# A change to a kernel

A Trainium2 kernel in raw Bass. Each change is traced through the code before it is run; then its result is given, and at the end why.

## The inputs

From the reference program:

~~~python
D_MODEL = 1024
BATCH = 1
SEQ = 512
DEPTH = 1
DEC_BATCH = 8
DEC_SEQ = 4
PAST_LEN = 4096
PAGE_SIZE = 128
HEAD_DIM = D_MODEL // 16
NSA_HEADS = 6
NSA_KV_HEADS = 2
NSA_GROUP = NSA_HEADS // NSA_KV_HEADS
NSA_WIDTH = NSA_HEADS * HEAD_DIM
NSA_KV_WIDTH = NSA_KV_HEADS * HEAD_DIM
CMP_BLOCK = 32
CMP_STRIDE = 16
CMP_HIDDEN = 2 * HEAD_DIM
SLC_BLOCK = 64
SLC_TOP = 8
NSA_WINDOW = 512
FORCE_SCORE = 1.0e4
DIL_PAIRS = ((128, 1), (512, 4), (2048, 16))
DIL_HEADS_PER_PAIR = 2
DIL_HEADS = DIL_HEADS_PER_PAIR * len(DIL_PAIRS)
DIL_WIDTH = DIL_HEADS * HEAD_DIM
POOL_WINDOWS = (2, 4, 8, 16)
POOL_WIDTH = D_MODEL // 4
POOL_GROUP_WIDTH = POOL_WIDTH // len(POOL_WINDOWS)
POOL_BUF = max(POOL_WINDOWS) - 1
MIX_WIDTH = NSA_WIDTH + DIL_WIDTH + POOL_WIDTH
IN_SPLITS = (NSA_WIDTH, 6 * NSA_KV_WIDTH, 3 * NSA_HEADS, 3 * DIL_WIDTH, POOL_WIDTH)
IN_COLS = sum(IN_SPLITS)
D_FF = 2816
Q_BLOCK = 128
NORM_EPS = 1e-6
SCALE = HEAD_DIM ** -0.5
~~~

The reference program's inputs, by name, type and shape:

~~~text
x_prompt: float32 [1, 512, 1024]
x_sample: float32 [8, 4, 1024]
cache_cmp_kv: float32 [1, 320, 128, 2, 2, 64]
cache_slc_kv: float32 [1, 320, 128, 2, 2, 64]
cache_win_kv: float32 [1, 8, 512, 2, 2, 64]
cache_dil0_kv: float32 [1, 8, 128, 2, 2, 64]
cache_dil1_kv: float32 [1, 8, 512, 2, 2, 64]
cache_dil2_kv: float32 [1, 8, 2048, 2, 2, 64]
state_pool: float32 [1, 8, 15, 256]
page_table: int32 [8, 32]
w_in: float32 [1, 1024, 2578]
w_out: float32 [1, 1024, 1024]
norm_gain: float32 [1, 3, 1024]
qk_gain: float32 [1, 6, 64]
ffn_in: float32 [1, 2, 1024, 5632]
ffn_out: float32 [1, 2, 2816, 1024]
cmp_w1: float32 [1, 2, 2048, 128]
cmp_b1: float32 [1, 2, 128]
cmp_w2: float32 [1, 2, 128, 64]
pool_w: float32 [1, 4, 64, 64]
pool_scale: float32 [1, 256]
~~~

## The kernel

This version passes the check below. Parts that the changes do not touch are left out, as marked.

~~~python
from contextlib import ExitStack
import numpy as np
import concourse.bass as bass
from concourse import mybir
F32 = mybir.dt.float32
F32R = mybir.dt.float32r
I32 = mybir.dt.int32
U32 = mybir.dt.uint32
ALU = mybir.AluOpType
ACT = mybir.ActivationFunctionType
AX = mybir.AxisListType
P = 128
D = 1024
KD = D // P
TP, NB, TS = 512, 8, 4
NS = NB * TS
T = TP + NS
HALF = T // 2
QT_TILES = TP // P
PAGE, PAST = 128, 4096
NPG = PAST // PAGE
HD = 64
FF = 2816
FCH = FF // P
BCH = FCH // 2
COLS = 2578
SLOT = BCH * P
RING = 4
# ... lines 29 to 38 left out
SCALE = HD ** -0.5
# ... lines 40 to 45 left out
IT_SLC, IT_WIN, IT_QB, IT_KB, IT_U, ITEMS = 3, 4, 5, 8, 11, 13
def const_layout():
    at, out = 0, {}
# ... lines 49 to 59 left out
CL, CN = const_layout()
def constants():
    c = np.zeros((P, CN), np.float32)
    def put(name, a):
        at, rows, n = CL[name]
        c[:rows, at:at + n] = a.reshape(rows, n)
# ... lines 66 to 75 left out
    seen = (np.arange(32)[None, None, :] * 16 + 31 <= pos) & (np.arange(32) < 31)[None, None, :]
# ... lines 77 to 92 left out
    last = np.zeros((P, 1))
# ... lines 94 to 107 left out
    for half in range(2):
        s[half * 16 + np.arange(P) // 8, half, np.arange(P)] = 1.0
    return s.reshape(NPG, 2 * P)
def build(nc, I, O):
    ctx = ExitStack()
    with ctx:
# ... lines 114 to 116 left out
        def sem(name):
            return ctx.enter_context(nc.semaphore(name))
# ... lines 119 to 123 left out
        place, at = {}, base
# ... lines 125 to 127 left out
        def put(name, shape, region, off=0, dt=F32):
            return nc.alloc_sbuf_tensor_at(name, shape, dt, offset=place[region] + 4 * off)
        XT = put("XT", [P, KD, T], "XT")
        HN = put("HN", [P, KD * T], "H")
        HNH = put("HNH", [P, KD, T], "H", dt=F32R)
        BIG = put("BIG", [P, 5 * COLS], "BIG")
        HIDH = put("HIDH", [P, BCH, T], "BIG", dt=F32R)
        HIDL = put("HIDL", [P, BCH, T], "BIG", BCH * T, dt=F32R)
        WR = put("WR", [P, 2 * RING * SLOT], "WR")
        WLO = put("WLO", [P, RING, SLOT], "WR", dt=F32R)
        WHI = put("WHI", [P, RING, SLOT], "WR", RING * SLOT, dt=F32R)
        QTR = put("QTR", [P, 11 * TP], "QTR")
        HNL = put("HNL", [P, KD, T], "QTR", dt=F32R)
        CKT = put("CKT", [P, NB, 256], "CKT")
        CV = put("CV", [P, NB, 2, P], "CV")
# ... lines 143 to 147 left out
        B1 = sb("B1", [P, 2])
        W2 = sb("W2", [P, 2, HD])
# ... lines 150 to 163 left out
        QN = sb("QN", [P, 11, NS])
# ... lines 165 to 168 left out
        PS = ctx.enter_context(nc.psum_tensor("PS", [P, 8, 512], F32))
# ... lines 170 to 173 left out
        QT = QTR[:, :].rearrange("p (m t) -> p m t", m=11)
        RAW = WR[:, 0:RING * SLOT].rearrange("p (s n) -> p s n", s=RING)
        HNF = QTR[:, 0:KD * T].rearrange("p (k t) -> p k t", k=KD)
        HIDF = BIG[:, BCH * T:2 * BCH * T].rearrange("p (n t) -> p n t", n=BCH)
        def const(name):
            at, rows, n = CL[name]
            return CO[0:rows, at:at + n]
        ident, ones = const("ident"), const("ones")
        eps = const("eps")
        RB = GB[:, 0, :, :]
        SQ, SQA = GB[:, 0, :, :], GB[:, 1, :, :]
        ld = {n: sem("ld_" + n) for n in ("const", "cw1", "small", "x", "page", "cw1b", "pieces")}
# ... lines 186 to 192 stand in the diff
        ck_ss, ck_sq, ck_n, ck_t = sem("ck_ss"), sem("ck_sq"), sem("ck_n"), sem("ck_t")
        landed = [sem(f"ring{s}_landed") for s in range(RING)]
        w_hi, w_lo, w_used = sem("w_hi"), sem("w_lo"), sem("w_used")
        rs = [{n: sem(f"rms{r}_{n}") for n in ("sq", "sum", "root", "f", "hi", "lo")} for r in range(3)]
# ... lines 197 to 202 stand in the diff
        po = {n: sem("po_" + n) for n in ("st", "stev", "dl", "mm", "ev")}
        pa = {n: sem("pa_" + n) for n in ("s", "sev", "nb", "exp", "p", "t", "tev", "pv", "oev",
                                          "cs", "cnb", "cexp", "cp")}
        sc = {n: sem("sc_" + n) for n in ("gx", "gm", "s", "mx", "mt", "dg", "bc", "sub", "exp", "sum", "den",
                                          "im", "imt", "pv", "rows", "turn", "ix")}
        sa = {n: sem("sa_" + n) for n in ("pack", "kt", "ktev", "ks", "add", "mx", "mt", "dg", "bc", "sub", "exp", "sum", "pv",
                                          "rev", "ot", "out", "ex")}
        ld_kv = [[sem(f"ld_kv{u}_pair{g}") for g in range(4)] for u in range(3)]
        ld_wd = [sem("ld_wd0"), sem("ld_wd1")]
        wo_ev = sem("wo_ev")
        mx = {n: sem("mix_" + n) for n in ("hi", "lo")}
        y_tr, y_ev, y_out = sem("y_tr"), sem("y_ev"), sem("y_out")
        cpy = sem("state_copies")
        block = ctx.enter_context(nc.Block())
# ... lines 217 to 231 stand in the diff
        QP = VV[:, :, :].rearrange("p a b -> p (a b)")[:, 0:5 * 384].rearrange("p (t g h d) -> p t g h d", t=5, g=3, h=2)
        SQT = GB[:, :, :, :].rearrange("p a b c -> p (a b c)")
        CW1B = WR[:, 0:4096].rearrange("p (v c e) -> p v c e", v=2, c=16)
        PCS = HN[0:32, 0:4096]
        o = 8192
        UT = WR[:, o:o + 1056].rearrange("p (c t) -> p c t", c=2)
        UTS = WR[:, o + 1056:o + 1360].rearrange("p (c b t) -> p c b t", c=2, b=NB)
        PTC = WR[:, o + 1360:o + 2384].rearrange("p (v s n) -> p v s n", v=2, s=8)
        HRW = WR[0:63, 4096 + 3208:4096 + 3464]
        HIDP = WR[:, o + 2384:o + 2512].rearrange("p (q n) -> p q n", q=4)
        PST = WR[0:120, o + 2512:o + 2768]
        CKTP = WR[:, o + 2768:o + 2800]
        CVPZ = WR[:, o + 2800:o + 2928]
        CVP = CVPZ[0:31, :]
        CKP = WR[0:31, o + 2928:o + 3056]
        T1 = BIG[:, 6400:7456].rearrange("p (c t) -> p c t", c=2)
        T2 = BIG[:, 7456:8512].rearrange("p (c t) -> p c t", c=2)
        T1S = BIG[:, 8512:8816].rearrange("p (c b t) -> p c b t", c=2, b=NB)
        T2S = BIG[:, 8816:9120].rearrange("p (c b t) -> p c b t", c=2, b=NB)
        DL = BIG[:, 9120:10144].rearrange("p (c t) -> p c t", c=2)
        DLS = BIG[:, 10144:10208].rearrange("p (c b t) -> p c b t", c=2, b=NB)
        PHD = BIG[:, 10208:10240].rearrange("p (c t) -> p c t", c=2)
        CKPS = BIG[0:31, 10240:10368]
        SB = BIG[:, 0:4608].rearrange("p (u b n) -> p u b n", u=3, b=3)
# ... lines 256 to 261 stand in the diff
        CMX, CDN, CWT = SM[:, 180:186], SM[:, 186:192], SM[:, 192:198]
        MX1 = SM[:, 198:201]
        def section_end(n):
            return -(-(SECTIONS[n][0] + SECTIONS[n][1] * HD) // CG)
        def tile_rows(tt):
            return P if tt < QT_TILES else NS
        def tok(tt):
            return slice(tt * P, tt * P + tile_rows(tt))
        units = []
        s_count = 0
        for i in range(QT_TILES):
            for hq in range(6):
# ... lines 274 to 286 left out
        KV = [WR[:, 0:8192], BIG[:, 0:8192], SAR[:, 24160:32352]]
        W0, W1 = BIG[:, 8192:11520], WR[:, 8192:11264]
        KWIN = [W0[:, 0:1024], W1[:, 0:1024]]
# ... lines 290 to 295 left out
        SCO = VVf[:, 0:336]
        EXS = [VVf[:, 336:672], VVf[:, 672:1008]]
# ... lines 298 to 321 left out
        def cached(b, x):
# ... lines 323 to 327 left out
            n, kk, at = ((4, KWIN, 120), (1, KDL0, 240), (4, KDL1, 248), (4, KDL2, 280))[x - 4]
            q = QA[:, b, :] if x == 4 else QD[:, x - 5, b, :]
            R = 24 if x == 4 else 8
            return [kk[w][:, j * 256:j * 256 + P] for j in range(n)], P, q, [ps[:, at + R * j:at + R * (j + 1)]
                                                                            for j in range(n)]
        def value_tiles(b):
            w, kv, ex = b % 2, KV[b % 3], EXS[b % 2]
# ... lines 335 to 341 left out
            at = lambda t, j: t[:, j * 256 + P:(j + 1) * 256]
# ... lines 343 to 349 left out
        def windows(V, link, u, a, b_, dl, n0, n, head):
            src, dst = u, a
            for step, w in enumerate((2, 4, 8, 16)):
                sh = w // 2
                c, q = step // 2, step % 2
                a_, s_ = dst[:, c:2], src[:, c:2]
                link(V.tensor_tensor(a_[..., w - 1:n], s_[..., w - 1:n], s_[..., w - 1 - sh:n - sh], ALU.add))
                r = slice(q * HD, (q + 1) * HD)
                pw = const("pool_w")[r, c:c + 1]
                if head:
                    hd = const("pool_head")[r, c * 16:(c + 1) * 16]
                    link(V.tensor_tensor(PHD[r, c, :], dst[r, c, n0:n0 + 16], hd, ALU.mult))
                    V.tensor_tensor(dl[r, c, 0:16], PHD[r, c, :], u[r, c, n0:n0 + 16], ALU.subtract)
                    m = n0 + 16
                else:
                    m = n0
                d = dl[r, c][..., m - n0:]
                if head:
                    link(V.tensor_tensor(d, dst[r, c][..., m:n], pw.to_broadcast([HD, n - m]), ALU.mult))
                    ins = V.tensor_tensor(d, d, u[r, c][..., m:n], ALU.subtract)
                else:
                    ins = V.scalar_tensor_tensor(d, dst[r, c][..., m:n], pw, u[r, c][..., m:n], ALU.mult, ALU.subtract)
                if step < 3:
                    link(ins)
                src, dst = dst, (b_ if dst is a else a)
            return ins
        @block.sync
        def _(sp):
# ... lines 378 to 387 left out
            def chunk_loads(f, first, c, used):
                src = I["ffn_in"][0, f].rearrange("(k p) n -> p k n", p=P)
                for gs in range(2):
# ... lines 391 to 393 left out
                    dst = RAW[:, sl, 0:KD * P].rearrange("p (k n) -> p k n", k=KD)
                    sp.dma_start(dst, src[:, :, bass.ds(c * P + gs * FF, P)]).then_inc(landed[sl], 16)
            def ffn_loads(f):
                for blk in range(2):
                    L = L_FFN[f] + blk * L_BLOCK
# ... lines 399 to 415 left out
                    src = I["ffn_out"][0, f].rearrange("(k p) n -> p k n", p=P)[:, blk * BCH:(blk + 1) * BCH, :]
# ... lines 417 to 423 left out
            for c in range(NCG):
                n = min(CG, COLS - c * CG)
                for x in range(2):
                    L = L_IN + 2 * c + x
# ... lines 428 to 483 left out
            for c in range(KD):
                L = L_OUT + c
# ... lines 486 to 490 left out
            for tt in range(5):
                R = tile_rows(tt)
                sp.wait_ge(y_ev, 2 * (tt + 1))
                dst = O["y_p"][0, tt * P:(tt + 1) * P, :] if tt < 4 else O["y_s"].rearrange("b t n -> (b t) n")
# ... lines 495 to 499 left out
        def _(pool):
# ... lines 501 to 514 left out
            for name, src, w in (("dil2_s", "cache_dil2_kv", 2048), ("dil1_s", "cache_dil1_kv", 512),
                                 ("win_s", "cache_win_kv", 512), ("dil0_s", "cache_dil0_kv", 128)):
                for b in range(NB):
                    pieces.append((O[name][0, b].rearrange("t x h d -> t (x h d)")[0:w - TS, :],
                                   I[src][0, b].rearrange("t x h d -> t (x h d)")[TS:w, :], copied))
                    copied += w - TS
            pieces.append((O["pool_s"][0][:, 0:15 - TS], I["state_pool"][0][:, TS:15], copied))
            assert len(pieces) == N_COPIES
            for dst, src, before in pieces:
                pool.wait_ge(w_used, 4 + 66 * before // copied)
                pool.dma_start(dst, src).then_inc(cpy, 16)
            n_link = [0]
            def link(ins):
                n_link[0] += 1
                ins.then_inc(p_ch, 1)
                pool.wait_ge(p_ch, n_link[0])
            pool.wait_ge(po["stev"], 1)
# ... lines 532 to 538 stand in the diff
                        u = (2 * t + h) * 1024
                        row = b * 8 + h * TS + t
                        pool.indirect_dma_start(KV[b % 3][0:SEL7, u:u + 1024], None, slc_rows,
                                                bass.IndirectOffsetOnAxis(ap=IXS[:, row:row + 1], axis=0))\
                            .then_inc(ld_kv[b % 3][t], 16)
# ... lines 544 to 549 stand in the diff
            load_slc(2)
            for b in range(3, NB):
                pool.wait_ge(sa["pv"], b - 2)
                pool.wait_ge(ld_wd[(b - 1) % 2], 64 * ((b - 1) // 2 + 1))
# ... lines 554 to 559 stand in the diff
                mm = pe.matmul(PS[:, 7, s * NB:(s + 1) * NB], SELP[:, s, :], PTF[:, :], start=True, stop=True)
            mm.then_inc(ix, 1)
            pe.wait_ge(ld["x"], 48)
            for k in range(KD):
                if k >= 6:
                    pe.wait_ge(x_ev, k - 5)
                for tt in range(4):
                    pe.transpose(PS[:, k % 6, tt * P:(tt + 1) * P], XIN[:, tt, k * P:(k + 1) * P], ident)
                pe.transpose(PS[:, 6, k * NS:(k + 1) * NS], XIN[0:NS, 4, k * P:(k + 1) * P], ident[0:NS, 0:NS])\
                    .then_inc(x_tr, 1)
            def rms(r):
                if r == 0:
                    pe.wait_ge(ld["const"], 16)
                pe.wait_ge(rs[r]["sq"], 1)
                for hf in range(2):
                    mm = pe.matmul(PS[:, hf, 0:HALF], ones, SQA[:, hf, :], start=True, stop=True)
# ... lines 576 to 637 stand in the diff
                return pe.matmul(out, a[1], b[0], start=False, stop=last)
            def weights(sl, k, n, w):
                return tuple(t[:, sl, k * w + n[0]:k * w + n[1]] for t in (WHI, WLO))
            def halves(hf):
                return slice(hf * HALF, (hf + 1) * HALF)
            def ffn(f):
                pe.sem_inc(ff[f]["free"], 2)
                r = rs[2 * f]
                for blk in range(2):
                    L0 = L_FFN[f] + blk * L_BLOCK
                    e0 = blk * (BCH + KD)
                    def chunk(m, it, step):
                        L, e = L0 + 2 * m, e0 + m
                        pe.wait_ge(ff[f]["free"], it * step + (e + 1))
# ... lines 652 to 699 left out
            for c in range(NCG):
                L = L_IN + 2 * c
# ... lines 702 to 725 left out
            for m in range(ITEMS):
# ... lines 727 to 729 left out
                for tt in range(5):
                    R = tile_rows(tt)
                    src = QP[0:R, tt, m, :, :].rearrange("p h d -> p (h d)") if m < 3 else \
                        PROJ[0:R, tt, pcol[m]:pcol[m] + P]
                    dst = PS[:, 2 * (m % 4), tt * P:(tt + 1) * P] if tt < 4 else PS[:, 2 * (m % 4) + 1, 0:NS]
# ... lines 735 to 812 left out
            mm.then_inc(po["mm"], 1)
            pe.wait_ge(sc["rows"], 1)
            pe.transpose(PS[0:SEL7, 7, 0:64], ROWS.rearrange("p s r -> p (s r)"), ident[0:64, 0:64]).then_inc(sc["turn"], 1)
            pe.wait_ge(pc["n"], 1)
            pe.transpose(PS[:, 2, 0:31], CKP, ident[0:31, 0:31]).then_inc(pc["t"], 1)
            pe.wait_ge(sc["ix"], 1)
            pe.wait_ge(pc["ev2"], 1)
            pe.wait_ge(po["ev"], 4)
            pe.wait_ge(po["stev"], 1)
            def scores(u):
# ... lines 823 to 834 stand in the diff
                for x, b in enumerate(U["br"]):
# ... lines 836 to 845 stand in the diff
                if B >= 2:
                    pe.wait_ge(pa["tev"], B - 1)
                if U["nsa"] and x == 2:
                    pe.wait_ge(pa["cp"], U["i"] + 1)
                    pe.transpose(PS[:, 3 + B % 2, 0:P], SC[:, U["hq"], :], ident).then_inc(pa["t"], 1)
                    return
                pe.wait_ge(pa["p"], U["s0"] + x + 1)
                for y in range(U["i"] + 1 - U["br"][x]["j0"]):
                    mm = pe.transpose(PS[:, 3 + B % 2, y * P:(y + 1) * P], SB[:, u % 3, x, y * P:(y + 1) * P], ident)
                mm.then_inc(pa["t"], 1)
            def values(u, x):
                U = units[u]
                B = 3 * u + x
                if x == 0 and u >= 2:
                    pe.wait_ge(pa["oev"], u - 1)
                pe.wait_ge(pa["tev"], B + 1)
# ... lines 862 to 883 left out
            def keys(b, x):
# ... lines 885 to 896 left out
                if x:
                    tiles, rows, q, dst = cached(b, x - 1)
# ... lines 899 to 919 left out
            def spread(b):
# ... lines 921 to 952 left out
            for oc in range(KD):
                L = L_OUT + oc
# ... lines 955 to 958 left out
                for hf in range(2):
                    for k in range(KD):
                        if oc == 0 and hf == 0:
                            pe.wait_ge(mx["hi"], k + 1)
                            pe.wait_ge(mx["lo"], k + 1)
# ... lines 964 to 967 left out
            rms(2)
            pe.wait_ge(rs[2]["root"], 1)
            ffn(1)
            for tt in range(5):
                R = tile_rows(tt)
                for hf in range(2):
                    x = 2 * tt + hf
                    if x >= 4:
                        pe.wait_ge(y_ev, x - 3)
                    for k in range(4):
                        mm = pe.transpose(PS[0:R, x % 4, k * P:(k + 1) * P], XT[:, 4 * hf + k, tok(tt)], ident)
# ... lines 979 to 984 stand in the diff
            act.dma_start(PT8[:, :], I["page_table"]).then_inc(ld["small"], 16)
            act.dma_start(B1[:, :], I["cmp_b1"][0].rearrange("v e -> e v")).then_inc(ld["small"], 16)
            act.dma_start(W2[:, :, :], I["cmp_w2"][0].rearrange("v e d -> e v d")).then_inc(ld["small"], 16)
            for q in range(2):
                act.dma_start(PW[q * HD:(q + 1) * HD, :, :],
                              I["pool_w"][0].rearrange("(c q) i e -> q i c e", q=2)[q]).then_inc(ld["small"], 16)
            act.dma_start(PSC[:, :], I["pool_scale"][0].rearrange("(c p) -> p c", p=P)).then_inc(ld["small"], 16)
            act.wait_ge(ld["small"], SMALL)
            def lead(L, n, it=0, step=0, shift=0):
# ... lines 994 to 1035 stand in the diff
                    for k in range(KD):
                        act.wait_ge(rs[r]["f"], hf * KD + k + 1)
                        act.activation(HNH[:, k, t], HNF[:, k, t], ACT.Copy).then_inc(rs[r]["hi"], 1)
            def ffn(f, after):
                for blk in range(2):
                    L0 = L_FFN[f] + blk * L_BLOCK
                    e0 = blk * (BCH + KD)
                    def chunk(m, it, step, nxt):
                        e = e0 + m
                        lead(L0 + 2 * m + 2, nxt, it, 2 * step)
                        lead(L0 + 2 * m + 3, nxt, it, 2 * step)
                        act.wait_ge(w_used, it * (2 * step) + (L0 + 2 * m + 1))
                        act.wait_ge(ff[f]["free"], it * step + (e + 1))
                        act.activation(GB[:, e % 2, :, :], PS[:, 4 * (e % 2):4 * (e % 2) + 2, 0:HALF], ACT.Silu)\
                            .then_inc(ff[f]["silu"], 1)
                        act.wait_ge(ff[f]["mul"], it * step + (blk * BCH + m + 1))
# ... lines 1052 to 1075 left out
            for x in range(5 * NCG):
# ... lines 1077 to 1083 left out
                src = PS[0:P, x % 8, 0:n] if tt < 4 else PS[P - NS:P, x % 8, 0:n]
# ... lines 1085 to 1092 left out
            for m in range(ITEMS):
                act.wait_ge(qt_mm, m + 1)
                dst = QT[:, m, :] if m < IT_U else UT[:, m - IT_U, 16:528]
# ... lines 1096 to 1102 left out
            for kv in range(2):
                act.wait_ge(pc["tr"], kv + 1)
                for h in range(2):
                    for s in range(2):
                        src = PS[h * HD:(h + 1) * HD, kv, :].rearrange("p (s u n) -> p s u n", s=8, u=2)[:, :, s, :]
                        last = act.activation(PTC[s * HD:(s + 1) * HD, kv, :, h * 32:(h + 1) * 32], src, ACT.Copy)
# ... lines 1109 to 1125 left out
            def exps(u):
                U = units[u]
# ... lines 1128 to 1132 left out
                for x, b in enumerate(U["br"]):
                    n = (i + 1 - b["j0"]) * P
                    y = x if U["nsa"] else 0
                    last = act.activation(SB[:, u % 3, x, 0:n], SB[:, u % 3, x, 0:n], ACT.Exp,
                                          bias=NBI[:, u % 3, y:y + 1], scale=SCALE, accum_out=DEN[:, u % 3, x:x + 1])
                last.then_inc(pa["exp"], 1)
            def tevac(u):
                U = units[u]
                for x in range(3):
                    B = 3 * u + x
# ... lines 1143 to 1152 left out
            def pack(b, t):
# ... lines 1154 to 1158 left out
                for h in range(2):
                    src = KV[b % 3][0:SEL7, (2 * t + h) * 1024:(2 * t + h + 1) * 1024].rearrange("p (j c) -> p j c", j=4)
# ... lines 1161 to 1178 left out
            def rows_out(b):
                act.wait_ge(sa["pv"], b + 1)
                if b:
                    act.wait_ge(sa["ot"], b)
                act.activation(OSR, PS[0:6, 6, :], ACT.Copy).then_inc(sa["rev"], 1)
                act.activation(OWR, PS[0:24, 7, 0:P], ACT.Copy).then_inc(sa["rev"], 1)
                act.activation(ODR, PS[0:8, 7, P:4 * P], ACT.Copy).then_inc(sa["rev"], 1)
# ... lines 1186 to 1203 left out
            for k in range(KD):
                act.activation(MIXH[:, k, :], MIXT[:, k, :], ACT.Copy).then_inc(mx["hi"], 1)
# ... lines 1206 to 1210 left out
            for x in range(1, 10, 2):
                R = tile_rows(x // 2)
                act.wait_ge(y_tr, x + 1)
                act.wait_ge(y_ev, x)
                act.activation(YO[0:R, x // 2, 512:1024], PS[0:R, x % 4, :], ACT.Copy).then_inc(y_ev, 1)
        @block.vector
        def _(dve):
            n_link = [0]
            def link(ins):
                n_link[0] += 1
# ... lines 1221 to 1226 stand in the diff
            V.tensor_scalar(IXC[:, :, :], PS[:, 7, 0:2 * NB].rearrange("p (s b) -> p s b", s=2), 8.0, RIP[:, 0:1],
                            ALU.mult, ALU.add).then_inc(ix, 1)
            for k in range(KD):
                dve.wait_ge(x_tr, k + 1)
                V.tensor_copy(XT[:, k, 0:TP], PS[:, k % 6, :]).then_inc(x_ev, 1)
            V.memset(HIDC[:, :, 255:256], 0.0)
            V.tensor_copy(XT[:, :, TP:T], PS[:, 6, 0:KD * NS].rearrange("p (k t) -> p k t", k=KD)).then_inc(x_ev, 1)
            def square(r, k):
                x = XT[:, k, :].rearrange("p (h t) -> p h t", h=2)
                if k == 0:
                    link(V.tensor_tensor(SQA, x, x, ALU.mult))
                    return
                link(V.tensor_tensor(SQ, x, x, ALU.mult))
                ins = V.tensor_tensor(SQA, SQA, SQ, ALU.add)
                if k < KD - 1:
                    link(ins)
                else:
                    ins.then_inc(rs[r]["sq"], 1)
# ... lines 1245 to 1247 left out
            dve.wait_ge(ld["small"], SMALL)
            def remain(L, n, it=0, step=0):
                sl = L % RING
# ... lines 1251 to 1293 stand in the diff
                dve.wait_ge(ck_sq, 1)
                link(V.reciprocal(SSC, SSC))
                link(V.tensor_tensor(ck3, ck3, SSC.unsqueeze(2).to_broadcast([P, 32, HD]), ALU.mult))
                V.tensor_tensor(ck3, ck3, QG[:, 1:2, :].to_broadcast([P, 32, HD]), ALU.mult).then_inc(ck_n, 1)
            def hn(r):
                if r:
                    dve.wait_ge(rs[r]["root"], 1)
                for hf in range(2):
                    t = slice(hf * HALF, (hf + 1) * HALF)
# ... lines 1303 to 1312 left out
            def ffn(f, after):
                for blk in range(2):
# ... lines 1315 to 1337 left out
                    for oc in range(KD):
# ... lines 1339 to 1343 left out
                        elif after:
                            remain(LO + oc + 2, after)
# ... lines 1346 to 1350 left out
                            ck_squares()
                        if (f, blk, oc) == (0, 0, 3):
                            ck_scale()
# ... lines 1354 to 1360 stand in the diff
            for n in range(4):
                last = V.tensor_copy(CKT[:, 2 * n:2 * n + 2, :], PS[:, 4 + n, :].rearrange("p (b c) -> p b c", b=2))
            hn(1)
# ... lines 1364 to 1406 left out
            for m in range(ITEMS):
                dve.wait_ge(qt_mm, m + 1)
                dst = QN[:, m, :] if m < IT_U else UTS[:, m - IT_U, :, 15:19]
                src = PS[:, 2 * (m % 4) + 1, 0:NS]
                if m >= IT_U:
                    src = src.rearrange("p (b t) -> p b t", b=NB)
# ... lines 1413 to 1432 left out
            for c in range(2):
                last = V.tensor_copy(UTS[:, c, :, 0:15], PS[:, 4, c * P:c * P + 120].rearrange("p (b t) -> p b t", b=NB))
# ... lines 1435 to 1520 left out
            def lift(u):
                U = units[u]
# ... lines 1523 to 1527 left out
                for x, b in enumerate(U["br"]):
                    B = U["s0"] + x
# ... lines 1530 to 1532 left out
                    if n:
                        src, dst = PS[:, B % 3, 0:n * P], s[:, 0:n * P]
# ... lines 1535 to 1549 left out
                        ins = V.tensor_reduce(MX[:, u % 3, x:x + 1], SB[:, u % 3, x, 0:(i + 1 - b["j0"]) * P], AX.X,
                                              ALU.max)
# ... lines 1552 to 1554 left out
            def weigh(u):
                U = units[u]
# ... lines 1557 to 1563 left out
                    link(V.tensor_tensor(w[:, 0:2], w[:, 0:2], GT[:, i, U["hq"] * 3 + 1:U["hq"] * 3 + 3], ALU.mult))
# ... lines 1565 to 1572 left out
            def out(u):
                U = units[u]
# ... lines 1575 to 1579 left out
                    V.tensor_copy(MIXT[r, U["hq"] // 2, c], PS[rh, 5 + u % 2, 0:P]).then_inc(pa["oev"], 1)
# ... lines 1581 to 1719 left out
~~~

## The check

Each version is built for the chip and then run in the instruction-level simulator with its race detector on. The run must end, and the outputs must be finite and agree with the reference within bounds. A version can fail by a data race, a semaphore race, a deadlock, NaN or inf, wrong values, a read of memory that it has not written, or a refusal by the build. The simulator fills memory that was never written with NaN and refuses most reads of bytes that still belong to an earlier tile.

## Change 1, to the kernel above

~~~diff
--- before.py
+++ after.py
@@ -186,7 +186,6 @@
         d_ch = sem("dve_chain")
         g_rows = [sem("g_rows0"), sem("g_rows1")]
         ix = sem("page_index_steps")
-        cw_parts = sem("cw1_parts")
         x_tr, x_ev = sem("x_tr"), sem("x_ev")
         t_done, ev_act, ev_dve = sem("t_done"), sem("ev_act"), sem("ev_dve")
         m_done, silu_done, w_done, w_copied = sem("m_done"), sem("silu_done"), sem("w_done"), sem("w_copied")
@@ -197,6 +196,7 @@
         ff = [{n: sem(f"ffn{f}_{n}") for n in ("silu", "free", "mul", "hi", "lo")} for f in range(2)]
         pj_mm, pj_ev = sem("pj_mm"), sem("pj_ev")
         hn_ss, hn_rt, qn, p_ch = sem("hn_ss"), sem("hn_rt"), sem("qn"), sem("pool_chain")
+        q_padded = sem("q_padded")
         qt_mm, qt_act, qt_dve = sem("qt_mm"), sem("qt_act"), sem("qt_dve")
         st_cmp, st_out = sem("st_cmp"), sem("st_out")
         pc = {n: sem("pc_" + n) for n in ("tr", "ev", "mm", "rows", "turn", "silu", "w", "ss", "rt", "n", "t", "ev2")}
@@ -217,15 +217,10 @@
         XIN = BIG[:, 0:5 * D].rearrange("p (t n) -> p t n", t=5)
         PB = [t[:, 0:8192].rearrange("p (h n) -> p h n", h=2) for t in (WR, BIG)]
         YO = BIG[:, 0:5 * D].rearrange("p (t n) -> p t n", t=5)
-        PCW = 258
-        CHUNK = 2 * 2 * 2 * PCW
-        PTX = [put(f"PT{n}", [P, 2, 2, 2, PCW], r, at + n % 2 * CHUNK, dt=F32R)
-               for n, (r, at) in enumerate((("BIG", 8192), ("BIG", 8192), ("H", 0), ("H", 0)))]
-        HIDC = BIG[:, 12320:12832].rearrange("p (u n) -> p u n", u=2)
-        CW1H = put("CW1H", [P, 2, 16, P], "QTR", dt=F32R)
-        CW1L = [put("CW1L0", [P, 16, P], "WR", 8192, dt=F32R), put("CW1L1", [P, 16, P], "CKT", dt=F32R)]
-        NCH = 8 * NB
-        CW1 = HN[:, 0:4096].rearrange("p (v c e) -> p v c e", v=2, c=16)
+        PTB = [BIG[:, 8192:12288].rearrange("p (h s n) -> p h s n", h=2, s=8),
+               HN[:, 0:4096].rearrange("p (h s n) -> p h s n", h=2, s=8)]
+        HIDC = BIG[:, 12288:12800].rearrange("p (u n) -> p u n", u=2)
+        CW1 = QTR[:, 0:4096].rearrange("p (v c e) -> p v c e", v=2, c=16)
         SELP = QTR[0:NPG, 4096:4096 + 2 * P].rearrange("p (s m) -> p s m", s=2)
         CK = VV[:, :, :].rearrange("p a b -> p (a b)")[:, 0:2048]
         CKS = CKT[:, :, :].rearrange("p b n -> p (b n)")
@@ -256,6 +251,7 @@
         PTS = BIG[:, 4608:6144].rearrange("p (u n) -> p u n", u=3)
         SC = BIG[:, 11776:12544].rearrange("p (h n) -> p h n", h=6)
         SS = SM[:, 0:110].rearrange("p (t n) -> p t n", t=5)
+        QZ = put("QZ", [P, 2, 12, P], "CKT")
         SSC = SM[:, 110:142]
         SSP = SM[0:31, 142:144]
         MX, DEN, WT, NBI = (SM[:, 144 + 9 * n:153 + 9 * n].rearrange("p (u n) -> p u n", u=3) for n in range(4))
@@ -532,7 +528,22 @@
             pool.wait_ge(qt_act, ITEMS + 8)
             pool.wait_ge(qt_dve, ITEMS)
             pool.wait_ge(st_out, 16 * N_STATES)
-            windows(nc.gpsimd, link, UT, T1, T2, DL, 16, 528, True).then_inc(po["dl"], 1)
+            link(windows(nc.gpsimd, link, UT, T1, T2, DL, 16, 528, True))
+            pool.sem_inc(po["dl"], 1)
+            def pad_queries(i):
+                if i >= 2:
+                    pool.wait_ge(pa["s"], 18 * (i - 1))
+                    pool.wait_ge(pa["cs"], 2 * (i - 1))
+                for m, item in ((0, 0), (3, IT_QB)):
+                    for h in range(2):
+                        r = slice(h * HD, (h + 1) * HD)
+                        link(nc.gpsimd.tensor_copy(QZ[r, i % 2, 2 * m + h:2 * m + h + 5:2, :],
+                                                   QT[r, item:item + 3, i * P:(i + 1) * P]))
+                pool.sem_inc(q_padded, 1)
+            pool.wait_ge(sc["pv"], 1)
+            link(nc.gpsimd.memset(QZ[:, :, :, :], 0.0))
+            for i in range(2):
+                pad_queries(i)
             def load_slc(b):
                 for t in range(TS):
                     for h in range(2):
@@ -544,6 +555,8 @@
             pool.wait_ge(sc["ix"], 1)
             pool.wait_ge(pc["mm"], 1)
             load_slc(0)
+            for i in range(2, QT_TILES):
+                pad_queries(i)
             pool.wait_ge(pa["pv"], 3 * NU)
             pool.wait_ge(pa["oev"], NU)
             load_slc(1)
@@ -554,6 +567,7 @@
                 load_slc(b)
         @block.tensor
         def _(pe):
+            pe.sem_inc(m_done, 4)
             pe.wait_ge(ld["page"], 48)
             pe.wait_ge(ix, 1)
             for s in range(2):
@@ -576,62 +590,67 @@
                 mm.then_inc(rs[r]["sum"], 1)
             pe.wait_ge(x_ev, KD + 1)
             pe.wait_ge(ix, 3)
+            pe.wait_ge(ld["cw1"], 16)
             pe.wait_ge(ld["small"], SMALL)
-            def turn_pieces(X, p):
-                b, kv, q = X // 8, X // 4 % 2, X % 4
-                if X % 8 == 0 and p == 0:
-                    pe.wait_ge(g_rows[b % 2], 32 * (b // 2 + 1))
-                if X >= 2:
-                    pe.wait_ge(ev_dve, 2 * (X - 2) + p + 1)
-                for j in range(2):
-                    c = (4 * q + 2 * j + p) * 256 + kv * P
+            def tr_unit(b, par, kv, j, rows_ready):
+                if rows_ready is not None:
+                    pe.wait_ge(g_rows[par], rows_ready)
+                n = b * 16 + (8 * kv + j + 1)
+                pe.wait_ge(ev_act, n)
+                pe.wait_ge(ev_dve, n)
+                for s in range(2):
                     for half in range(2):
-                        mm = pe.transpose(PS[:, 2 * (X % 2) + p, j * 256 + half * P:j * 256 + (half + 1) * P],
-                                          PB[b % 2][:, half, c:c + P], ident)
+                        c = (2 * j + s) * 256 + kv * P
+                        mm = pe.transpose(PS[:, j % 4, s * 256 + half * P:s * 256 + (half + 1) * P],
+                                          PB[par][:, half, c:c + P], ident)
                 mm.then_inc(t_done, 1)
-            def hidden(X, after):
-                n, kv, q, pt = X // 4, X // 4 % 2, X % 4, PTX[X % 4]
-                pe.wait_ge(ev_dve, 2 * (X + 1))
-                if q == 0 and n >= 2:
-                    pe.wait_ge(silu_done, n - 1)
-                out = PS[:, 4 + n % 2, :].rearrange("p (h m) -> p h m", h=2)
-                for x in range(4):
-                    j, c = x // 2, x % 2
-                    w = 8 * c + 2 * q + j
-                    hi, lo = CW1H[:, kv, w, :], CW1L[kv][:, w, :]
-                    pe.matmul(out, hi, pt[:, 0, j, :, c:c + 256], start=(q == 0 and x == 0), stop=False)
-                    pe.matmul(out, hi, pt[:, 1, j, :, c:c + 256], start=False, stop=False)
-                    mm = pe.matmul(out, lo, pt[:, 0, j, :, c:c + 256], start=False, stop=(q == 3 and x == 3))
-                    if x == 3:
-                        mm.then_inc(m_done, 1)
-                    if x in after:
-                        after[x]()
-            def second(n):
-                kv = n % 2
-                pe.wait_ge(silu_done, n + 1)
-                if n >= 2:
-                    pe.wait_ge(w_copied, n - 1)
+            def hidden(b, kv, h, spread):
+                m = 2 * kv + h
+                pe.wait_ge(ev_act, b * 16 + (4 + 8 * kv + 8))
+                pe.wait_ge(ev_dve, b * 16 + (4 + 8 * kv + 8))
+                pe.wait_ge(silu_done, b * 4 + (m + 1))
+                for c in range(2):
+                    for s in range(8):
+                        mm = pe.matmul(PS[:, 4 + m % 2, 0:255], CW1[:, kv, 8 * c + s, :], PTB[kv][:, h, s, c:c + 255],
+                                       start=(c == 0 and s == 0), stop=(c == 1 and s == 7))
+                        if (c, s) in spread:
+                            spread[(c, s)]()
+                mm.then_inc(m_done, 1)
+            def second(b, m):
+                pe.wait_ge(silu_done, b * 4 + (2 + m + 1))
+                pe.wait_ge(w_copied, b * 4 + (m + 3))
                 for ct in range(2):
-                    for h in range(2):
-                        c = (ct * 2 + h) * HD
-                        mm = pe.matmul(PS[:, 6 + n % 2, c:c + HD], HIDC[:, h, ct * P:(ct + 1) * P], W2[:, kv, :],
-                                       start=True, stop=True)
+                    c = (ct * 4 + m) * HD
+                    mm = pe.matmul(PS[:, 6 + m % 2, c:c + HD], HIDC[:, m % 2, ct * P:(ct + 1) * P], W2[:, m // 2, :],
+                                   start=True, stop=True)
                 mm.then_inc(w_done, 1)
-            pe.wait_ge(cw_parts, 3)
-            for X in range(2):
-                for p in range(2):
-                    turn_pieces(X, p)
-            for X in range(NCH):
-                after = {}
-                if X + 2 < NCH:
-                    after = {2 * p + 1: (lambda X=X, p=p: turn_pieces(X + 2, p)) for p in range(2)}
-                elif X == NCH - 1:
-                    after = {0: lambda: rms(0)}
-                if X >= 4 and X % 4 == 0:
-                    after[2] = lambda X=X: second(X // 4 - 1)
-                hidden(X, after)
-            second(2 * NB - 1)
-            pe.wait_ge(w_copied, 2 * NB)
+            def compress(b, par, count, last):
+                T1u = lambda j: (lambda: tr_unit(b, par, 1, j, None))
+                at = [(0, 1), (0, 4), (0, 7), (1, 2)]
+                hidden(b, 0, 0, {at[n]: T1u(n) for n in range(4)})
+                hidden(b, 0, 1, {**{at[n]: T1u(4 + n) for n in range(4)}, (1, 5): lambda: second(b, 0)})
+                nxt = {} if last else {at[n]: (lambda n=n: tr_unit(b + 1, 1 - par, 0, n, count if n == 0 else None))
+                                       for n in range(4)}
+                hidden(b, 1, 0, {**nxt, (1, 5): lambda: second(b, 1)})
+                if last:
+                    pe.wait_ge(ev_act, 4 + 16 * NB)
+                    pe.wait_ge(ev_dve, 4 + 16 * NB)
+                    rms(0)
+                nxt = {} if last else {at[n]: (lambda n=n: tr_unit(b + 1, 1 - par, 0, 4 + n, None)) for n in range(3)}
+                hidden(b, 1, 1, {**nxt, (1, 5): lambda: second(b, 2)})
+                if not last:
+                    tr_unit(b + 1, 1 - par, 0, 7, None)
+                second(b, 3)
+            for j in range(8):
+                tr_unit(0, 0, 0, j, 32 if j == 0 else None)
+            with pe.Fori(0, NB // 2 - 1) as it:
+                compress(it * 2, 0, it * 32 + 32, False)
+                compress(it * 2 + 1, 1, it * 32 + 64, False)
+            compress(NB - 2, 0, 32 * (NB // 2), False)
+            compress(NB - 1, 1, 0, True)
+            pe.wait_ge(ev_act, 4 + 16 * NB)
+            pe.wait_ge(ev_dve, 4 + 16 * NB)
+            pe.wait_ge(w_copied, 4 + 4 * NB)
             def three(out, a, b, first, last):
                 pe.matmul(out, a[0], b[0], start=first, stop=False)
                 pe.matmul(out, a[0], b[1], start=False, stop=False)
@@ -823,12 +842,12 @@
                 U = units[u]
                 i = U["i"]
                 if U["new"]:
+                    pe.wait_ge(q_padded, i + 1)
                     if i:
                         pe.wait_ge(pa["cp"], i)
                     for hq in range(6):
-                        r = slice(hq // 3 * HD, hq // 3 * HD + HD)
-                        mm = pe.matmul(PS[:, 7, hq * 32:hq * 32 + 31], QT[r, hq % 3, i * P:(i + 1) * P],
-                                       CKTP[r, 0:31], start=True, stop=True)
+                        mm = pe.matmul(PS[:, 7, hq * 32:hq * 32 + 31], QZ[:, i % 2, 2 * (hq % 3) + hq // 3, :],
+                                       CKTP[:, 0:31], start=True, stop=True)
                         if hq % 3 == 2:
                             mm.then_inc(pa["cs"], 1)
                             pe.wait_ge(pa["cs"], 2 * i + hq // 3 + 1)
@@ -836,10 +855,10 @@
                     B = U["s0"] + x
                     if B >= 3:
                         pe.wait_ge(pa["sev"], B - 2)
-                    r = slice(b["h"] * HD, b["h"] * HD + HD)
                     n = (i + 1 - b["j0"]) * P
-                    pe.matmul(PS[:, B % 3, 0:n], QT[r, b["q"], i * P:(i + 1) * P],
-                              QT[r, b["k"], b["j0"] * P:(i + 1) * P], start=True, stop=True).then_inc(pa["s"], 1)
+                    m = 2 * (b["q"] if b["q"] < 3 else b["q"] - IT_QB + 3) + b["h"]
+                    pe.matmul(PS[:, B % 3, 0:n], QZ[:, i % 2, m, :],
+                              QT[:, b["k"], b["j0"] * P:(i + 1) * P], start=True, stop=True).then_inc(pa["s"], 1)
             def turn(u, x):
                 U = units[u]
                 B = 3 * u + x
@@ -979,6 +998,8 @@
                     mm.then_inc(y_tr, 1)
         @block.scalar
         def _(act):
+            act.sem_inc(ev_act, 4)
+            act.sem_inc(silu_done, 2)
             act.dma_start(NG[:, :, :], I["norm_gain"][0].rearrange("r (k p) -> p r k", p=P)).then_inc(ld["small"], 16)
             act.dma_start(QG[:, :, :].rearrange("p a d -> p (a d)"),
                           I["qk_gain"].rearrange("l a d -> l (a d)").to_broadcast([P, 6 * HD])).then_inc(ld["small"], 16)
@@ -994,42 +1015,52 @@
                 sl = L % RING
                 act.wait_ge(landed[sl], it * (4 * step) + 16 * (L // RING + 1))
                 act.activation(WHI[:, sl, 0:n], RAW[:, sl, 0:n], ACT.Copy).then_inc(w_hi, 1)
-            def evac_hi(X, p):
-                act.wait_ge(t_done, 2 * X + p + 1)
-                if X >= 4:
-                    act.wait_ge(m_done, X - 3)
-                for h in range(2):
-                    last = act.activation(PTX[X % 4][p * HD:(p + 1) * HD, 0, :, h, 0:256],
-                                          PS[h * HD:(h + 1) * HD, 2 * (X % 2) + p, :].rearrange("p (j n) -> p j n", j=2),
+            def evac(b, kv, j):
+                n = 8 * kv + j
+                act.wait_ge(t_done, b * 16 + (n + 1))
+                act.wait_ge(m_done, b * 4 + (2 * kv + 2))
+                for s in range(2):
+                    last = act.activation(PTB[kv][s * HD:(s + 1) * HD, 0, j, :], PS[0:HD, j % 4, s * 256:(s + 1) * 256],
                                           ACT.Copy)
                 last.then_inc(ev_act, 1)
-            def silu(n):
-                act.wait_ge(m_done, 4 * (n + 1))
-                if n:
-                    act.wait_ge(w_done, n)
-                act.activation(HIDC[:, :, 0:255], PS[:, 4 + n % 2, :].rearrange("p (h m) -> p h m", h=2)[:, :, 0:255], ACT.Silu,
-                               bias=B1[:, n % 2:n % 2 + 1]).then_inc(silu_done, 1)
+            def silu(b, m):
+                act.wait_ge(m_done, b * 4 + (4 + m + 1))
+                act.wait_ge(w_done, b * 4 + (m + 1))
+                act.activation(HIDC[:, m % 2, 0:255], PS[:, 4 + m % 2, 0:255], ACT.Silu, bias=B1[:, m // 2:m // 2 + 1])\
+                    .then_inc(silu_done, 1)
+            def compress(b, last):
+                for j in range(4):
+                    evac(b, 1, j)
+                silu(b, 0)
+                for j in range(4, 8):
+                    evac(b, 1, j)
+                if last:
+                    lead(0, KD * P)
+                    lead(1, KD * P)
+                silu(b, 1)
+                if not last:
+                    for j in range(4):
+                        evac(b + 1, 0, j)
+                silu(b, 2)
+                if last:
+                    rms(0)
+                if not last:
+                    for j in range(4, 7):
+                        evac(b + 1, 0, j)
+                silu(b, 3)
+                if not last:
+                    evac(b + 1, 0, 7)
             def rms(r):
                 if r == 0:
                     act.wait_ge(ld["const"], 16)
                 act.wait_ge(rs[r]["sum"], 1)
                 act.activation(RB, PS[:, 0:2, 0:HALF], ACT.Sqrt, bias=eps, scale=1.0 / D).then_inc(rs[r]["root"], 1)
-            act.wait_ge(ld["cw1"], 16)
-            for v in range(2):
-                act.activation(CW1H[:, v, :, :], CW1[:, v, :, :], ACT.Copy).then_inc(cw_parts, 1)
-            for X in range(2):
-                for p in range(2):
-                    evac_hi(X, p)
-            for X in range(NCH):
-                if X + 2 < NCH:
-                    for p in range(2):
-                        evac_hi(X + 2, p)
-                elif X == NCH - 1:
-                    lead(0, KD * P)
-                    lead(1, KD * P)
-                    rms(0)
-                if X % 4 == 3:
-                    silu(X // 4)
+            act.sem_inc(w_done, 2)
+            for j in range(8):
+                evac(0, 0, j)
+            with act.Fori(0, NB - 1) as it:
+                compress(it, False)
+            compress(NB - 1, True)
             def parts(r):
                 for hf in range(2):
                     t = slice(hf * HALF, (hf + 1) * HALF)
@@ -1221,6 +1252,8 @@
                 ins.then_inc(d_ch, 1)
                 dve.wait_ge(d_ch, n_link[0])
             V = nc.vector
+            dve.sem_inc(ev_dve, 4)
+            dve.sem_inc(w_copied, 4)
             dve.wait_ge(ld["page"], 48)
             V.tensor_copy(PTF[:, :], PTI[:, :]).then_inc(ix, 1)
             dve.wait_ge(ix, 2)
@@ -1251,43 +1284,52 @@
                 dve.wait_ge(w_hi, it * step + (L + 1))
                 V.tensor_tensor(WLO[:, sl, 0:n], RAW[:, sl, 0:n], WHI[:, sl, 0:n].bitcast(F32), ALU.subtract)\
                     .then_inc(w_lo, 1)
-            def evac_lo(X, p):
-                dve.wait_ge(ev_act, 2 * X + p + 1)
-                for h in range(2):
-                    pt = PTX[X % 4][p * HD:(p + 1) * HD, :, :, h, 0:256]
-                    src = PS[h * HD:(h + 1) * HD, 2 * (X % 2) + p, :].rearrange("p (j n) -> p j n", j=2)
-                    last = V.tensor_tensor(pt[:, 1], src, pt[:, 0].bitcast(F32), ALU.subtract)
+            def evac(b, kv, j):
+                n = 8 * kv + j
+                dve.wait_ge(t_done, b * 16 + (n + 1))
+                dve.wait_ge(m_done, b * 4 + (2 * kv + 2))
+                for s in range(2):
+                    last = V.tensor_copy(PTB[kv][s * HD:(s + 1) * HD, 1, j, :],
+                                         PS[HD:P, j % 4, s * 256:(s + 1) * 256])
                 last.then_inc(ev_dve, 1)
             CKb = CK.rearrange("p (b c n) -> p b c n", b=NB, c=2)
-            def rows_out(n):
-                dve.wait_ge(w_done, n + 1)
-                dst = CV[:, n // 2, :, :] if n % 2 else CKb[:, n // 2, :, :]
-                V.tensor_copy(dst, PS[:, 6 + n % 2, 0:256].rearrange("p (c n) -> p c n", c=2)).then_inc(w_copied, 1)
-            dve.wait_ge(cw_parts, 2)
-            V.tensor_tensor(CW1L[0][:, :, :], CW1[:, 0, :, :], CW1H[:, 0, :, :].bitcast(F32), ALU.subtract)
-            V.tensor_tensor(CW1L[1][:, :, :], CW1[:, 1, :, :], CW1H[:, 1, :, :].bitcast(F32), ALU.subtract).then_inc(cw_parts, 1)
-            dve.wait_ge(cw_parts, 3)
-            for pt in PTX:
-                V.memset(pt[:, :, :, :, 256:PCW].bitcast(F32), 0.0)
-            for X in range(2):
-                for p in range(2):
-                    evac_lo(X, p)
-            for X in range(NCH):
-                if X + 2 < NCH:
-                    for p in range(2):
-                        evac_lo(X + 2, p)
-                if X % 2 and X >= NCH - 16:
-                    square(0, (X + 16 - NCH) // 2)
-                if X == NCH - 1:
+            def rows_out(b, m):
+                dve.wait_ge(w_done, b * 4 + (2 + m + 1))
+                src = PS[:, 6 + m % 2, :].rearrange("p (c q d) -> p c q d", c=2, q=4)[:, :, m, :]
+                dst = CKb if m < 2 else CV[:, :, :, :]
+                h = m % 2
+                bb = bass.ds(b, 1) if not isinstance(b, int) else slice(b, b + 1)
+                V.tensor_copy(dst[:, bb, :, h * HD:(h + 1) * HD].rearrange("p a c d -> p (a c) d"), src)\
+                    .then_inc(w_copied, 1)
+            def compress(b, last):
+                for j in range(8):
+                    evac(b, 1, j)
+                    if last:
+                        square(0, j)
+                rows_out(b, 0)
+                if not last:
+                    for j in range(4):
+                        evac(b + 1, 0, j)
+                rows_out(b, 1)
+                if not last:
+                    for j in range(4, 7):
+                        evac(b + 1, 0, j)
+                else:
                     remain(0, KD * P)
                     remain(1, KD * P)
                     inverse()
-                if X >= 4 and X % 4 == 0:
-                    rows_out(X // 4 - 1)
-            rows_out(2 * NB - 1)
+                rows_out(b, 2)
+                if not last:
+                    evac(b + 1, 0, 7)
+                rows_out(b, 3)
+            for j in range(8):
+                evac(0, 0, j)
+            with dve.Fori(0, NB - 1) as it:
+                compress(it, False)
+            compress(NB - 1, True)
             ck3 = CK.rearrange("p (n d) -> p n d", d=HD)
             def ck_squares():
-                dve.wait_ge(w_copied, 2 * NB)
+                dve.wait_ge(w_copied, 4 + 4 * NB)
                 link(V.tensor_tensor(CKS, CK, CK, ALU.mult))
                 V.tensor_reduce(SSC, CKS.rearrange("p (n d) -> p n d", d=HD), AX.X, ALU.add).then_inc(ck_ss, 1)
             def ck_scale():
@@ -1354,7 +1396,7 @@
                         if f == 0 and blk == 1:
                             dve.wait_ge(ff[f]["free"], 2 + eo + oc + 1)
                             square(1, oc)
-            dve.wait_ge(m_done, NCH)
+            dve.wait_ge(m_done, 4 + 4 * NB)
             hn(0)
             ffn(0, KH * CG)
             dve.wait_ge(ck_t, 1)
~~~

### Trace

1. Hunks in order.
- Semaphores: `cw_parts` goes, `q_padded` comes.
- Buffers: `PTX`, `CW1H` and `CW1L` go. `PTB` is BIG 8192:12288 and HN 0:4096, `HIDC` is BIG 12288:12800, `CW1` is QTR 0:4096, and `QZ` [P,2,12,P] starts in region CKT.
- Pool: `po["dl"]` becomes a sequencer increment after a link. `pad_queries` is added, for i=0,1 before `load_slc(0)` and i=2,3 after it.
- PE: `m_done` starts at 4. Transposes use banks 0-3, `hidden` banks 4-5, `second` banks 6-7, with a Fori over it=0..2. Scores read `QZ`.
- ACT: `ev_act` += 4, `silu_done` += 2, `w_done` += 2, and a Fori over b=0..6.
- DVE: `ev_dve` += 4, `w_copied` += 4, the same Fori, new final counts.

2. Do the moved buffers overlap live bytes? `SELP` is QTR 4096:4352, beside `CW1`. `PB[1]` is BIG 0:8192 and XIN is BIG 0:5120, both below `PTB[0]`. BIG holds 5*2578=12890 words and HIDC ends at 12800. HN holds 8*544=4352 and `PTB[1]` ends at 4096. Later HIDH and HIDL end at 11968, below HIDC. HNF and HNL overwrite CW1, and `dve.wait_ge(m_done, 4 + 4 * NB)` precedes `hn(0)`: 4+32=36 needs every hidden group. The memset of HIDC column 255 follows the name to its new place, and silu writes only 0:255.

3. Who fills CW1 before its first read? The load is in omitted lines and uses the name `CW1`. PE now has `pe.wait_ge(ld["cw1"], 16)`, the value ACT waited for before. The removed `cw_parts` waits leave with the copies they guarded.

4. Transpose banks. Unit g=16b+8kv+j waits `ev_act` and `ev_dve` at g+1. With the initial 4, that value means unit g-4, the last user of bank j%4, is evacuated. g=0..3 pass at once; g=4 needs 5, so evac 0; g=127 needs 128, so evac 123. Evac waits `t_done` g+1. Both hold.

5. Does evac overwrite PTB under a matmul? `m_done >= 4b+2kv+2`. For b=0 the values are 2 and 4, met by the initial 4, and nothing has been read yet. For b=3, kv=0: 14 = 4+8+2, so hidden(2,0,1) is done. For b=3, kv=1: 16, so batch 2 is wholly done. Hidden waits 16b+8kv+12, which is 4 plus all units of that kv.

6. HIDC and banks 4-7. Hidden m waits `silu_done` 4b+m+1 = 2+(4b+m-2)+1, the silu two earlier. Silu waits `w_done` 4b+m+1, so the second two earlier. Second waits `w_copied` 4b+m+3 = 4+(4b+m-2)+1. rows_out waits 4b+m+3 = 2+4b+m+1. Each is exact. `w_done` has two sources: ACT adds 2 before its first silu, and PE's first increment waits for that silu, so no wait can be met by the wrong one.

7. Can ACT and DVE reading one transpose bank collide? ACT reads PS[0:HD], DVE PS[HD:P]: quadrants 0-1 against 2-3. The Trainium skill's PSUM page says accesses to different quadrants of one bank may coincide, and that they ran clean when measured. Their PTB writes differ in h, so the bytes are disjoint. PE's rewrite waits for both.

8. Rows and loop values. The gather wait for b=1 is g_rows[1]≥32 (it=0), for b=2 g_rows[0]≥64, for b=6 (it=2) 128, for b=7 g_rows[1]≥128. These equal the old 32*(b//2+1). `t_done` stays at 16 per batch and 128 in all, so omitted waits on it keep their meaning.

9. Arithmetic. Column (2j+s)*256 puts parity s in partition half s and weight j in 8c+j, matching the old w=2q+j with p as parity. `PTB[kv][:, h, s, c:c+255]` ends at 256 for c=1, inside the row. Second writes (ct*4+m)*64; the view `(c q d)` with q=m reads that. The destination halves h=m%2 of CK and CV rows match the old (ct,h,d) order. Both matmul operands are float32. Start flags in banks 6-7 clear bits but each product there is a single matmul, so nothing accumulates.

10. Deadlock in a middle batch? PE hidden(b,0,1) carries units 12-15, needing evacs 8-11, which ACT runs before silu(b,0). Silu(b,0) needs hidden(b,0,0), already issued, and second(b-1,2), issued in the previous batch. Units for b+1, j=4..6 sit in hidden(b,1,1) and need evacs 0..2, which follow silu(b,1) on ACT and rows_out(b,0) on DVE; both come from earlier PE work. Unit 7 is issued before second(b,3), while ACT's silu(b,3) precedes evac 7; neither needs the other. No cycle.

11. Last batch. `pe.wait_ge(ev_act, 132)` and the same wait on `ev_dve` before `rms(0)` free banks 0-1. `square(0,j)` is interleaved after evac(7,1,j), whose transposes come from earlier hidden calls. ACT reaches rms after silu(7,2), which needs only hidden(7,1,0). DVE `inverse()` comes before rows_out(7,2); PE's second(7,2) needs w_copied 33 and second(7,3) needs 34, both given by rows_out(7,0) and (7,1). The leads write WHI at WR 5632:8064, over PB[0] bytes last transposed for b=6. The RAW load waits are omitted from view.

12. QZ size: 2*12*128=3072 words against CKT's 8*256=2048, so 1024 words fall past it. What lies there? The placement lines are omitted. The added pool wait is `sc["pv"]`, the score phase's value product, which would cover CV as well as CKT if CV follows. The printed lines show no later user of either except `KV[2]`, loaded after `pa["pv"]` 3*NU.

13. QZ indices. m=0 writes h, h+2, h+4; m=3 writes 6+h, 8+h, 10+h, at most 11. Scores read 2*(hq%3)+hq//3, and 2*m+h with q 5..7 mapped to 3..5. These match. The other half is zeroed by a linked memset, so K=128 adds zero times the other head's key. QT rows for both heads are evacuated (`qt_act, ITEMS + 8`). CKTP's upper half was read before for hq≥3, so it is written. Slice starts 0 and 64 are legal, and all QZ work is in SBUF.

14. QZ reuse. Block 2 writes slot 0 after `pa["s"]>=18` and `pa["cs"]>=2`. Per block 6 NSA units with two branches give 12 and the six dilated heads give 6, so 18; cs gives 2. PE waits q_padded i+1, incremented after linked copies. PE's blocks 0 and 1 are padded before any `pa` wait, so there is no cycle. The wait on `sc["pv"]` comes after `po["dl"]` is given, so PE's pool products can proceed.

15. `po["dl"]` now fires after a wait on the final windows op, so completion is kept.

16. Weighing: every count closes. The riskiest access is the QZ memset over CKT and past its end, closed by `pool.wait_ge(sc["pv"], 1)` as far as the printed lines show; the region order and the omitted increment remain unseen. The forecast is that the version passes.

Verdict before the run: it passes the check (chance of passing: 80 in 100).

### Result

The version failed with a data race.

~~~text
RaceCondition: Serialization hazard (Pool instruction with Q7 core 4 reading SBUF partitions 64-79 then Pool instruction with Q7 core 0 reading SBUF partitions 64-79): the earlier instruction completes at semaphore $235 >= 32 and engine Pool has only waited for $235 >= 0 when the current instruction issues; two Q7 cores both reading, or both writing, the same 16 SBUF partitions at the same time can corrupt data and hang the Pool engine (seen on trn2 hardware). Make the Pool engine wait for the earlier instruction's completion before it issues the current one.
Earlier instruction:
I-680 :  PL DMACopy out=[dt.float32@WR_55_set+1024:[[11264, 112], [1, 1024]]] in=[dt.float32@in_cache_slc_kv_set:[[1024, 10240], [1, 1024]], dt.uint32@IXS_set+4:[[64, 112], [1, 1]], R[Pool_last_index_678]] queue=qPoolDynamic mode=Copy oob_is_err=True cce_op=AluOpType.bypass single_packet=False ant_dge_precooked=False  update:S[ld_kv0_pair0]+=16
Current instruction:
I-703 :  PL TensorCopy wait:S[pool_chain]>=26 out=[dt.float32@QZ_66_set+196736:[[3072, 64], [256, 3], [1, 128]]] in=[dt.float32@QTR_58_set+360704:[[5632, 64], [512, 3], [1, 128]]]  update:S[pool_chain]++1
~~~

## Trying a fix

The earlier instruction is I-680, the gather for b=0, h=1, t=0: its index read starts at `IXS_set+4`, its output at `WR_55_set+1024`, and it covers 112 partitions, so core 4 reads 64-79. It raises `ld_kv0_pair0` ($235) to 32. The current one is I-703, the `TensorCopy` of the h=1 half, whose operand starts at partition 64, so core 0 reads 64-79. Its wait is on `pool_chain`, which covers no gather. The change set this off with `for i in range(2, QT_TILES):` after `load_slc(0)`. The other three pairs have the same slip, two gathers each. Pool must see all four semaphores at 32 before padding resumes. Waiting there keeps the early gather; earlier pads are linked, and the later `load_slc` calls precede no compute.

~~~diff
--- before.py
+++ after.py
@@ -556,4 +556,6 @@
             pool.wait_ge(pc["mm"], 1)
             load_slc(0)
+            for t in range(TS):
+                pool.wait_ge(ld_kv[0][t], 32)
             for i in range(2, QT_TILES):
                 pad_queries(i)
~~~

Each pair semaphore receives two completions of 16 in `load_slc(0)`, so 32 covers all eight gathers. The next additions to them come from `load_slc(3)`, issued later by Pool, so they are ordered after these waits. The gathers depend on no later padding, so no cycle forms. The remaining risk is a second fault: `QZ` runs 1024 words past `CKT`, and left-out loads may reuse those bytes while queries are still read. A pass is likelier than not. Chance of passing: 77 in 100.

The patched version passed the check.

The run confirms that waiting for all eight gathers clears the race and that the `QZ` overhang the forecast feared causes no reported failure; the patched version was not run on a chip. The patch cures the fault. It gives up the overlap of the block 2 and 3 padding with the b=0 gathers. Moving that padding ahead of `load_slc(0)` is another choice, which would issue the gathers after it; no run tested it.

## Why change 1 failed

The rule, from the message, is that two Q7 cores must not both read, or both write, the same 16 partitions at once. It holds for a pair of reads although they conflict over no data. The Trainium skill's GPSIMD page adds that consecutive Pool instructions are no barrier between cores. A chip would be at risk too: corrupted data or a hung Pool engine. In the passing kernel, Pool's computes preceded `load_slc(0)`, and only waits stood between it and `load_slc(1)`.

The trace in hindsight. Step 1 recorded that `pad_queries` for i=2,3 comes after `load_slc(0)`, but no later step looked at that neighbour. Step 14 checked the reuse of `QZ` against PE and the absence of a cycle, but nothing of Pool against Pool. Step 16 then said that every count closes and named the `QZ` memset as the riskiest access; the gathers' count on each `ld_kv[0][t]` was not closed on Pool before `pad_queries(2)`.

The printed code showed the gap. `r = slice(h * HD, (h + 1) * HD)` starts at 64 for h=1, the gathers read `IXS[:, row:row + 1]` and signal `ld_kv`, and `link` waits only on `p_ch`. The GPSIMD page's warning should have prompted the question, though it describes the read-after-write case.

Step 11 says that ACT's silu(7,2) "needs only hidden(7,1,0)". It also needs `w_done` 28+2+1 = 31, given by second(7,0). That was issued earlier inside hidden(7,0,1), so the conclusion of no deadlock there stands. Step 12 ties `KV[2]` to the `QZ` bytes without a printed address for `SAR`.

To carry over. When Pool compute with operands starting at a non-zero partition is added behind Pool-issued indirect DMAs, check that something makes Pool wait for those DMAs' completion at their full counts, directly or through other engines, even where the two only read and share no data.
